# A change to a kernel

A Trainium2 kernel in Tile for eight cores. Each change is traced through the code before it is run; then its result is given, and at the end why.

## The inputs

From the reference program:

~~~python
D_MODEL = 1024
BATCH = 1
SEQ = 1024
DEPTH = 1
MEM_LEN = 256
HEAD_DIM = 64
NSA_HEADS = 16
NSA_KV_GROUPS = 4
NSA_HPG = NSA_HEADS // NSA_KV_GROUPS
CMP_LEN = 32
CMP_STRIDE = 16
CMP_HIDDEN = 256
SEL_BLOCK = 64
SEL_TOPK = 8
WINDOW = 512
Q_BLOCK = 128
ROPE_THETA = 500000.0
ROPE_DIM = HEAD_DIM // 4
RNN_WIDTH = D_MODEL
RNN_BLOCKS = 16
RNN_BLOCK_DIM = RNN_WIDTH // RNN_BLOCKS
CONV_WIDTH = 4
RGLRU_C = 8.0
XATTN_HEADS = 4
XATTN_WIDTH = XATTN_HEADS * HEAD_DIM
D_FF = 4 * D_MODEL
N_BRANCHES = 3
RMS_EPS = 1e-6
NSA_Q = NSA_HEADS * HEAD_DIM
NSA_KV = NSA_KV_GROUPS * HEAD_DIM
NSA_GATES = NSA_HEADS * 3
IN_WIDTHS = (NSA_Q, NSA_KV, NSA_KV, NSA_KV, NSA_KV, NSA_KV, NSA_KV, NSA_GATES,
             RNN_WIDTH, RNN_WIDTH, XATTN_WIDTH, N_BRANCHES * D_MODEL)
D_IN = sum(IN_WIDTHS)
kernel_name = "hybrid_nsa_rglru_gated_block"
~~~

The reference program's inputs, by name, type and shape, before any split over the cores:

~~~text
x: bfloat16 [1, 1024, 1024]
mem: bfloat16 [1, 256, 1024]
g_mix: bfloat16 [1, 1024]
w_in: bfloat16 [1, 1024, 7984]
cmp_pos_k: bfloat16 [1, 32, 64]
cmp_pos_v: bfloat16 [1, 32, 64]
w_cmp_k1: bfloat16 [1, 2048, 256]
w_cmp_k2: bfloat16 [1, 256, 64]
w_cmp_v1: bfloat16 [1, 2048, 256]
w_cmp_v2: bfloat16 [1, 256, 64]
conv_w: bfloat16 [1, 4, 1024]
conv_b: bfloat16 [1, 1024]
w_rg_a: bfloat16 [1, 16, 64, 64]
b_rg_a: bfloat16 [1, 1024]
w_rg_i: bfloat16 [1, 16, 64, 64]
b_rg_i: bfloat16 [1, 1024]
rg_lambda: bfloat16 [1, 1024]
g_mem: bfloat16 [1, 1024]
w_mem_kv: bfloat16 [1, 1024, 512]
w_xo: bfloat16 [1, 256, 1024]
w_o: bfloat16 [1, 1024, 1024]
g_mlp: bfloat16 [1, 1024]
w_up: bfloat16 [1, 1024, 4096]
w_down: bfloat16 [1, 4096, 1024]
g_final: bfloat16 [1024]
~~~

## The kernel

This version passes the check below. Parts that the changes do not touch are left out, as marked.

~~~python
import numpy as np
import ml_dtypes
from concourse import mybir, bass
D_MODEL, SEQ, HD = 1024, 1024, 64
BF, F32, F32R = mybir.dt.bfloat16, mybir.dt.float32, mybir.dt.float32r
ACT = mybir.ActivationFunctionType
ALU = mybir.AluOpType
AX = mybir.AxisListType
NEG = -1.0e30
EPS = 1e-6
OFF_KC, OFF_VC, OFF_KS, OFF_VS, OFF_KW, OFF_VW = 1024, 1280, 1536, 1792, 2048, 2304
OFF_G, OFF_XR, OFF_GR, OFF_QX, OFF_M = 2560, 2608, 3632, 4656, 4912
K = 1024
def input_shard_spec():
    ch = (None, ("core_a", "core_b", "hbm"))
    return {
        "conv_w": (None, None, ("core_a", "core_b", "hbm")),
        "conv_b": ch, "b_rg_a": ch, "b_rg_i": ch, "rg_lambda": ch,
        "w_rg_a": (None, ("core_a", "core_b", "hbm"), None, None),
        "w_rg_i": (None, ("core_a", "core_b", "hbm"), None, None),
    }
def make_tables():
    inv = 1.0 / (500000.0 ** (np.arange(0, 16, 2, dtype=np.float32) / np.float32(16)))
    def angles(pos):
        ang = pos.astype(np.float32)[:, None] * inv[None, :].astype(np.float32)
        return np.cos(ang).astype(np.float32), np.sin(ang).astype(np.float32)
    b = lambda a: a.astype(ml_dtypes.bfloat16)
    c, s = angles(np.arange(SEQ))
    rope = np.stack([np.concatenate([c, c], 1).T, np.concatenate([-s, s], 1).T]).astype(np.float32)
# ... lines 30 to 37 left out
    for h in range(2):
        tf[h, :, 0:128] = np.eye(128)
        tf[h, :63, 128:160] = np.concatenate([cc, cc, -cs, cs], 1)
        tf[h, :, 160:416] = (np.arange(16)[None, :] < np.arange(16)[:, None]).astype(np.float32).reshape(1, 256)
        for j in range(4):
            t = (2 * j + h) * 128 + q
            keys = 2 * j * 128 + np.arange(256)
            tb[h, :, j * 256:(j + 1) * 256] = np.where(keys[None, :] <= t[:, None], 0.0, NEG)
            n = np.arange(64)
            ok = (16 * n[None, :] + 31 <= t[:, None]) & (n[None, :] < 63)
            tb[h, :, 1536 + j * 64:1600 + j * 64] = np.where(ok, 0.0, NEG)
            if j >= 2:
                keys = (2 * j - 4) * 128 + np.arange(256)
                tb[h, :, 1024 + (j - 2) * 256:1280 + (j - 2) * 256] = np.where(keys[None, :] > t[:, None] - 512, 0.0, NEG)
                sblk = np.arange(16)
                cur = (t // 64)[:, None]
                forced = (sblk == 0)[None, :] | (sblk[None, :] == cur) | (sblk[None, :] == cur - 1)
                future = sblk[None, :] * 64 > t[:, None]
                o = 416 + (j - 2) * 32
                tf[h, :, o:o + 16] = np.where(forced | future, 0.0, 1.0)
                tf[h, :, o + 16:o + 32] = np.where(forced, 1e30, np.where(future, -1e30, 0.0))
            else:
                npad = np.maximum(511 - t, 0)
                tf[h, :, 480 + 2 * j] = np.where(npad > 0, 0.0, -NEG)
                tf[h, :, 481 + 2 * j] = npad
    hot = np.zeros((16, 1024), np.float32)
    for i in range(16):
        hot[i, i * 64:(i + 1) * 64] = 1.0
    return dict(rope=rope, rm=rm, tf=tf, tb=b(tb), hot=hot, idb=b(np.eye(128, dtype=np.float32)))
def kernel(tc, ins, outs):
    nc = tc.nc
    GROUPS = [list(range(8))]
# ... lines 70 to 73 left out
    V, S, PE, P = nc.vector, nc.scalar, nc.tensor, nc.gpsimd
    SP = nc.sync
    w_in = ins["w_in"][0].rearrange("(k p) f -> p k f", p=128)
    with tc.sbuf_pool(name="big", bufs=1) as big, tc.psum_pool(name="ps", bufs=2) as pp, tc.psum_pool(
            name="p1", bufs=1) as p1:
        def T(off, shape, dt, name):
            return big.tile(shape, dt, name=name, offset=int(off))
        def psA(dt=F32, shape=(128, 1024)):
            return pp.tile(list(shape), dt, name="psA", tag="A")
        def psB(dt=F32, shape=(128, 512)):
            return pp.tile(list(shape), dt, name="psB", tag="B")
        def psC(dt=F32, shape=(128, 512)):
            return p1.tile(list(shape), dt, name="psC", tag="C")
        def psO(dt=F32, shape=(128, 512)):
            return p1.tile(list(shape), dt, name="psO", tag="O")
        so = [int(186.75 * K)]
        def small(shape, dt, name):
            n = int(np.prod(shape[1:])) * (2 if dt == BF else 4)
            n = (n + 31) // 32 * 32
            t = T(so[0], shape, dt, name)
            so[0] += n
            assert so[0] <= 212480, (name, so[0])
            return t
        def half_tiles(ap):
            return ap.rearrange("p (j h t) -> p j h t", h=2, t=128)[:, :, bass.ds(hf, 1), :].rearrange("p j h t -> p (j h) t")
        x = ins["x"][0]
        xt = [T((64 + 2 * t) * K, [128, 1024], BF, f"x{t}") for t in range(8)]
        idb = small([128, 128], BF, "idb")
        gmix = small([128, 8], BF, "gmix")
        wcb = T(116 * K, [128, 8, 128], BF, "wcb")
# ... lines 104 to 106 left out
        SP.dma_start(out=xt[0][:], in_=x[0:128, :])
        S.dma_start(out=idb[:], in_=tab["idb"][:, :])
        S.dma_start(out=gmix[:], in_=ins["g_mix"][0].rearrange("(k p) -> p k", p=128))
        for t in range(1, 4):
# ... lines 111 to 121 left out
        CR = T(166.5 * K, [128, 1024], F32, "CR")
        SR = T(170.5 * K, [128, 1024], F32, "SR")
# ... lines 124 to 161 left out
        SP.dma_start(out=kts[64:80, :].bitcast(F32), in_=tab["hot"][:, :])
        memt = [T((182.75 + 2 * i) * K, [128, 1024], BF, f"mem{i}") for i in range(2)]
        for i in range(2):
            SP.dma_start(out=memt[i][:], in_=ins["mem"][0, i * 128:(i + 1) * 128, :])
        gmem = small([128, 8], BF, "gmem")
        SP.dma_start(out=gmem[:], in_=ins["g_mem"][0].rearrange("(k p) -> p k", p=128))
# ... lines 168 to 178 left out
        def rsqrt_mean(out, ss, n):
            V.tensor_scalar(out=ss, in0=ss, scalar1=1.0 / 1024.0, scalar2=EPS, op0=ALU.mult, op1=ALU.add)
            P.tensor_tensor(out=out, in0=ss, in1=expo[:, 0:n], op=ALU.pow)
# ... lines 182 to 186 left out
        def stats(h):
            r = rstd[:, 4 * h:4 * h + 4]
            rsqrt_mean(r, ssq[:, 4 * h:4 * h + 4], 4)
            V.tensor_tensor(out=diag[:, 4 * h:4 * h + 4, :], in0=idf.unsqueeze(1).to_broadcast([128, 4, 128]),
                            in1=r.unsqueeze(2).to_broadcast([128, 4, 128]), op=ALU.mult)
            pr = psC()
            PE.matmul(pr[:], onesr[:], diag[:, 4 * h:4 * h + 4, :], start=True, stop=True)
            S.copy(rbc[:, h * 512:(h + 1) * 512], pr[:])
        for t in range(8):
            S.activation(junk[:], xt[t][:], ACT.Square, accum_out=ssq[:, t:t + 1])
            pt = psB(BF, (128, 8, 128))
            for k in range(8):
                PE.transpose(pt[:, k, :], xt[t][:, k * 128:(k + 1) * 128], idb[:])
            dst = xgb[:, :, t * 128:(t + 1) * 128]
            V.tensor_tensor(out=xg32[:, :, t * 128:(t + 1) * 128], in0=pt[:],
# ... lines 202 to 213 left out
        V.tensor_scalar(out=rown[:], in0=rstd[:].rearrange("p (j h) -> p j h", h=2)[:, :, bass.ds(hf, 1)].rearrange("p j h -> p (j h)"),
                        scalar1=0.5, scalar2=None, op0=ALU.mult)
        def proj(w, c0, rhs):
            ps = psA()
            for i in range(2):
                for k in range(8):
                    PE.matmul(ps[:, i * 512:(i + 1) * 512], w[:, k, c0:c0 + 128], rhs(k, i), start=(k == 0), stop=(k == 7))
            return ps
        seq = lambda k, i: xg32[:, k, i * 512:(i + 1) * 512]
        P.tensor_tensor(out=CR[:], in0=CR[:], in1=rbc[:], op=ALU.mult)
        P.tensor_tensor(out=SR[:], in0=SR[:], in1=rbc[:], op=ALU.mult)
# ... lines 225 to 233 left out
        QT = T(154 * K, [128, 4, 512], F32R, "QT")
# ... lines 235 to 238 left out
        pq = psA()
        v4 = lambda ap: ap.rearrange("p (j t) -> p j t", j=4)
        for c in range(2):
            for k in range(8):
# ... lines 243 to 277 left out
        V.tensor_scalar(out=lam[:, 3:4], in0=prf[:, 7:8], scalar1=-1.0, scalar2=0.0, op0=ALU.mult, op1=ALU.max)
        V.tensor_tensor(out=lam[:, 2:3], in0=lam[:, 2:3], in1=lam[:, 3:4], op=ALU.add)
        V.tensor_scalar(out=lam[:, 4:5], in0=lam[:, 2:3], scalar1=-4.0, scalar2=None, op0=ALU.mult)
        V.tensor_scalar(out=lam[:, 5:6], in0=lam[:, 2:3], scalar1=4.0, scalar2=None, op0=ALU.mult)
        hb = small([128, 2], F32, "hb")
        V.tensor_scalar(out=hb[:], in0=prf[:, 5:7], scalar1=0.5, scalar2=None, op0=ALU.mult)
        mss = small([128, 2], F32, "mss")
        mrs = small([128, 2], F32, "mrs")
        xm = small([128, 4], F32, "xm")
        xs = small([128, 4], F32, "xs")
        vv_ = T(152 * K, [128, 8, 128], BF, "vv_")
        def values(half):
            ps = psB(F32, (128, 4, 128))
            for tt in range(4):
                t = half * 4 + tt
                for k in range(8):
                    PE.matmul(ps[:, tt, :], xgb[:, k, t * 128:(t + 1) * 128], wv[:, k, :], start=(k == 0), stop=(k == 7))
            V.tensor_tensor(out=vv_[:, half * 4:half * 4 + 4, :], in0=ps[:],
                            in1=rstd[:, half * 4:half * 4 + 4].unsqueeze(2).to_broadcast([128, 4, 128]), op=ALU.mult)
        values(0)
        SG = T(162 * K, [128, 4, 268], F32, "SG")
# ... lines 299 to 303 left out
        V.tensor_scalar(out=SG[:], in0=SG[:], scalar1=0.5, scalar2=0.5, op0=ALU.mult, op1=ALU.add)
        kcT = small([64, 64], F32R, "kcT")
        vcb = small([64, 64], BF, "vcb")
        def fill_compress():
# ... lines 308 to 328 left out
                P.tensor_tensor(out=klo[0:64, g], in0=kcvf[0:64, h], in1=khi[0:64, g], op=ALU.subtract)
                yield 1.7
            hid = T(126 * K, [128, 2, 2, 66], F32, "hid")
            zz = lambda r, a, st, sp: PE.matmul(a, zr[r, 0:128], zr[r, 0:132].rearrange("p (a b) -> p a b", a=2), start=st, stop=sp)
            for i in (1, 0):
                ph = psB(F32, (128, 2, 66))
                rows = slice(i * 64, (i + 1) * 64)
                zz(rows, ph[:], True, False)
                n = 0
                for l in range(32):
                    for c in range(2):
                        for src in ((khi, klo) if i == 0 else (khi,)):
                            if l < 16:
                                rhs, dst = src[rows, bass.ds(l, 64, step=16)], ph[:, c, 0:64]
                            else:
                                rhs, dst = src[rows, bass.ds(16 + l, 64, step=16)], ph[:, c, 1:65]
                            PE.matmul(dst, w1[rows, l, c * 128:(c + 1) * 128], rhs, start=False, stop=False)
                            n += 1
                            if n in (32, 64, 96):
                                yield 1.3
                zz(rows, ph[:], False, True)
                V.tensor_copy(hid[:, i], ph[:])
            V.tensor_tensor(out=bia[:], in0=hid[:, :, :, 0], in1=hid[:, :, :, 64], op=ALU.add)
            hh = T(132 * K + 2112, [128, 2, 2, 64], F32, "hh")
            for i in range(2):
                V.tensor_tensor(out=hh[:, i], in0=hid[:, i, :, 1:65], in1=bia[:, i].unsqueeze(2).to_broadcast([128, 2, 64]),
                                op=ALU.add)
            h2 = T(126 * K, [128, 2, 2, 64], F32, "h2")
            V.tensor_tensor(out=h2[:], in0=hh[:], in1=hh[:], op=ALU.mult)
            V.tensor_scalar(out=h2[:], in0=h2[:], scalar1=0.044715, scalar2=1.0, op0=ALU.mult, op1=ALU.add)
            V.tensor_tensor(out=h2[:], in0=h2[:], in1=hh[:], op=ALU.mult)
            yield 0.5
            S.activation(h2[:], h2[:], ACT.Tanh, scale=0.7978845608028654)
            V.tensor_scalar(out=h2[:], in0=h2[:], scalar1=1.0, scalar2=0.5, op0=ALU.add, op1=ALU.mult)
            hidr = T(94784, [128, 2, 2, 64], F32R, "hidr")
            V.tensor_tensor(out=hidr[:], in0=h2[:], in1=hh[:], op=ALU.mult)
            yield 0.5
            pk = psB(F32, (128, 2, 64))
            for i in range(2):
# ... lines 368 to 380 left out
        RF = lambda i, nm: T(64 * K + 4160 * i, [128, 1028], F32, nm)
        RB = lambda i, nm: T(64 * K + 24960 + 2080 * i, [128, 1024], BF, nm)
        def fill_rnn():
            def proj_rnn(i, dst, o=0):
                for hlf in range(2):
                    ps = psB()
                    for k in range(8):
                        PE.matmul(ps[:], wrnn[i][:, k, :], xgb[:, k, hlf * 512:(hlf + 1) * 512], start=(k == 0), stop=(k == 7))
                    V.tensor_tensor(out=dst[:, o + hlf * 512:o + hlf * 512 + 512], in0=ps[:], in1=rbc[:, hlf * 512:hlf * 512 + 512],
                                    op=ALU.mult)
                    yield 1.7
            xr = RF(0, "xr")
            P.memset(xr[:, 0:3], 0.0)
            yield from proj_rnn(0, xr, 3)
            xc = RF(1, "xc")
            P.tensor_scalar(out=xc[:, 0:1024], in0=xr[:, 0:1024], scalar1=prf[:, 0:1], scalar2=prf[:, 4:5], op0=ALU.mult, op1=ALU.add)
            gr = RF(3, "gr")
            yield from proj_rnn(1, gr)
            th1 = RF(4, "th1")
            yield from proj_rnn(2, th1)
            for t in range(1, 4):
                V.scalar_tensor_tensor(out=xc[:, 0:1024], in0=xr[:, t:t + 1024], scalar=prf[:, t:t + 1], in1=xc[:, 0:1024],
                                       op0=ALU.mult, op1=ALU.add)
                yield 0.6
            xcb = RB(0, "xcb")
            P.tensor_copy(xcb[:], xc[:, 0:1024])
            g2 = RF(5, "g2")
            S.activation(g2[:, 0:1024], gr[:, 0:1024], ACT.Square)
            P.tensor_scalar(out=g2[:, 0:1024], in0=g2[:, 0:1024], scalar1=0.044715, scalar2=1.0, op0=ALU.mult, op1=ALU.add)
            P.tensor_tensor(out=g2[:, 0:1024], in0=g2[:, 0:1024], in1=gr[:, 0:1024], op=ALU.mult)
            yield 0.6
            th1b = T(122 * K, [128, 1024], BF, "th1b")
            S.activation(th1b[:], th1[:, 0:1024], ACT.Tanh, scale=0.5)
            yield 0.6
            S.activation(g2[:, 0:1024], g2[:, 0:1024], ACT.Tanh, scale=0.7978845608028654)
            ggb = T(120 * K, [128, 1024], BF, "ggb")
            V.scalar_tensor_tensor(out=ggb[:], in0=g2[:, 0:1024], scalar=1.0, in1=gr[:, 0:1024], op0=ALU.add, op1=ALU.mult)
            yield 0.6
            thr, thi = RF(2, "thr"), RF(3, "thi")
            for i, dst in enumerate((thr, thi)):
                for hlf in range(2):
                    ps = psB()
                    PE.matmul(ps[:], wbd[:, i, :], xcb[:, hlf * 512:(hlf + 1) * 512], start=True, stop=True)
# ... lines 424 to 432 left out
            m2 = RF(5, "m2")
            S.activation(m2[:, 0:1024], aa[:, 0:1024], ACT.Square)
            V.scalar_tensor_tensor(out=m2[:, 0:1024], in0=m2[:, 0:1024], scalar=1.0, in1=tl[:, 0:1024], op0=ALU.add, op1=ALU.mult)
            yield 0.6
            S.activation(m2[:, 0:1024], m2[:, 0:1024], ACT.Sqrt)
            yield 0.6
            V.scalar_tensor_tensor(out=m2[:, 0:1024], in0=m2[:, 0:1024], scalar=0.5, in1=xc[:, 0:1024], op0=ALU.mult, op1=ALU.mult)
            yield 0.6
            hs = RF(2, "hs")
            V.tensor_tensor_scan(out=hs[:, 0:1024], data0=aa[:, 0:1024], data1=m2[:, 0:1024], initial=0.0, op0=ALU.mult, op1=ALU.add)
            yield 1.0
            V.scalar_tensor_tensor(out=hs[:, 0:1024], in0=hs[:, 0:1024], scalar=0.25, in1=ggb[:], op0=ALU.mult, op1=ALU.mult)
            yield 0.6
            ysr = T(184.75 * K, [128, 1024], BF, "ysr")
            V.scalar_tensor_tensor(out=ysr[:], in0=th1b[:], scalar=1.0, in1=hs[:, 0:1024], op0=ALU.add, op1=ALU.mult)
            box_["ysr"] = ysr
            yield 0.6
        def fill_x():
            uT = box_["uT"]
            memT = T(132 * K, [128, 8, 256], BF, "memT")
            for i in range(2):
                S.activation(T(108 * K, [128, 1024], BF, f"mjunk{i}")[:], memt[i][:], ACT.Square, accum_out=mss[:, i:i + 1])
            rsqrt_mean(mrs[:], mss[:], 2)
            for i in range(2):
                memn = T((108 if i == 0 else 106) * K, [128, 1024], BF, f"memn{i}")
                P.tensor_scalar(out=memn[:], in0=memt[i][:], scalar1=mrs[:, i:i + 1], scalar2=None, op0=ALU.mult)
                yield 0.2
                pm = psB(BF, (128, 1024))
                for k in range(8):
                    PE.transpose(pm[:, k * 128:(k + 1) * 128], memn[:, k * 128:(k + 1) * 128], idb[:])
                V.tensor_tensor(out=memT[:, :, i * 128:(i + 1) * 128], in0=pm[:].rearrange("p (a b) -> p a b", a=8),
                                in1=gmem[:].unsqueeze(2).to_broadcast([128, 8, 128]), op=ALU.mult)
                yield 0.8
            kxT = T(96 * K, [128, 2, 256], F32R, "kxT")
            vx = T(98 * K, [128, 2, 256], BF, "vx")
            qxr = T(99 * K, [128, 256], F32, "qxr")
            qxT = T(100 * K, [128, 2, 128], F32R, "qxT")
            pq = psB()
            for k in range(8):
                PE.matmul(pq[:, 0:256], uT[:, k, :], wqx[:, k, :], start=(k == 0), stop=(k == 7))
            S.mul(qxr[:], pq[:, 0:256], 0.125)
            yield 1.0
            pk = psB()
            for c in range(2):
                for k in range(8):
                    PE.matmul(pk[:, c * 256:(c + 1) * 256], wmem[:, k, c * 128:(c + 1) * 128], memT[:, k, :],
                              start=(k == 0), stop=(k == 7))
            S.copy(kxT[:], pk[:].rearrange("p (a b) -> p a b", a=2))
            yield 1.8
            pq = psB()
            for c in range(2):
                PE.transpose(pq[:, c * 128:(c + 1) * 128], qxr[:, c * 128:(c + 1) * 128], idf)
            S.copy(qxT[:], pq[:, 0:256].rearrange("p (a b) -> p a b", a=2))
            pk = psB()
            for m in range(2):
                for k in range(8):
                    PE.matmul(pk[:, m * 256:(m + 1) * 256], memT[:, k, m * 128:(m + 1) * 128], wmem[:, k, 256:512],
                              start=(k == 0), stop=(k == 7))
            S.copy(vx[:], pk[:].rearrange("p (a b) -> p a b", a=2))
            yield 1.8
            HORD = (0, 2, 1, 3)
            pxs = T(101 * K, [128, 4, 256], BF, "pxs")
            for hp in range(2):
                px = psB(F32, (128, 2, 256))
                for i in range(2):
                    hx = HORD[2 * hp + i]
                    r = slice((hx % 2) * 64, (hx % 2) * 64 + 64)
                    PE.matmul(px[:, i, :], qxT[r, hx // 2, :], kxT[r, hx // 2, :], start=True, stop=True)
                V.tensor_reduce(out=xm[:, 2 * hp:2 * hp + 2], in_=px[:], axis=AX.X, op=ALU.max, negate=True)
                for i in range(2):
                    ii = 2 * hp + i
                    S.activation(pxs[:, ii, :], px[:, i, :], ACT.Exp, bias=xm[:, ii:ii + 1], accum_out=xs[:, ii:ii + 1])
                yield 0.8
            V.reciprocal(xs[:], xs[:])
            th2 = T(106 * K, [128, 8, 128], BF, "th2")
            for g in range(2):
                pg = psB(F32, (128, 4, 128))
                for c in range(4):
                    for k in range(8):
                        PE.matmul(pg[:, c, :], wm2[:, k, (4 * g + c) * 128:(4 * g + c + 1) * 128], uT[:, k, :], start=(k == 0), stop=(k == 7))
                S.activation(th2[:, 4 * g:4 * g + 4, :], pg[:], ACT.Tanh, scale=0.5)
                yield 1.7
            P.tensor_scalar(out=th2[:], in0=th2[:], scalar1=0.5, scalar2=0.5, op0=ALU.mult, op1=ALU.add)
            pT = psB(BF, (128, 8, 128))
            for i in range(4):
                for m in range(2):
                    PE.transpose(pT[:, i * 2 + m, :], pxs[:, i, m * 128:(m + 1) * 128], idb[:])
            pxT = T(103 * K, [128, 8, 128], BF, "pxT")
            V.tensor_copy(pxT[:], pT[:])
            yield 0.7
            po = psB()
            ox = T(105 * K, [128, 4, 64], BF, "ox")
            for i, hx in enumerate(HORD):
                for m in range(2):
                    PE.matmul(po[:, i * 64:(i + 1) * 64], pxT[:, i * 2 + m, :], vx[:, m, hx * 64:(hx + 1) * 64],
                              start=(m == 0), stop=(m == 1))
            V.tensor_tensor(out=ox[:].rearrange("p (a b) c -> p b a c", a=2), in0=po[:, 0:256].rearrange("p (b a c) -> p b a c", a=2, b=2),
                            in1=xs[:].rearrange("p (b a) -> p b a", a=2).unsqueeze(3).to_broadcast([128, 2, 2, 64]), op=ALU.mult)
            yield 0.5
            pT = psB(BF, (128, 2, 128))
            for c in range(2):
                PE.transpose(pT[:, c, :], ox[:, 2 * c:2 * c + 2, :].rearrange("p a b -> p (a b)"), idb[:])
            oxT = T(105.5 * K, [128, 2, 128], BF, "oxT")
            V.tensor_copy(oxT[:], pT[:])
            yield 0.5
            ygx = T(182.75 * K, [128, 8, 128], BF, "ygx")
            box_["ygx"] = ygx
            for g in range(2):
                py = psB(F32, (128, 4, 128))
                for c in range(4):
                    for k in range(2):
                        PE.matmul(py[:, c, :], wxo[:, k, (4 * g + c) * 128:(4 * g + c + 1) * 128], oxT[:, k, :], start=(k == 0), stop=(k == 1))
                V.tensor_tensor(out=ygx[:, 4 * g:4 * g + 4, :], in0=py[:], in1=th2[:, 4 * g:4 * g + 4, :], op=ALU.mult)
                yield 0.6
        box_ = {}
        own = pid * 128
        ysn = T(178.5 * K, [128, 4, 2, 256], BF, "ysn")
        Pb = [T((166.5 + 2 * i) * K, [128, 1024], BF, f"pb{i}") for i in range(3)]
        PTb = [T((172.5 + 2 * i) * K, [128, 8, 128], BF, f"ptb{i}") for i in range(3)]
        two = lambda shape, dt, name: [small(shape, dt, name + str(i)) for i in range(2)]
        ec = small([128, 4, 64], F32, "ec")
        pcb = small([128, 4, 64], BF, "pcb")
        pcT = small([64, 512], BF, "pcT")
        accs = [small([128, 4, 64], F32, f"acc{i}") for i in range(4)]
        tmpo = two([128, 4, 64], F32, "tmpo")
        yb = small([128, 256], BF, "yb")
        sts = [small([128, 16], F32, f"st{i}") for i in range(4)]
# ... lines 560 to 566 left out
        def qtile(j, h, kr):
            return QT[0:kr, h, j * 128:(j + 1) * 128]
        def branch(j, win):
            kt0 = 2 if (win and j == 3) else 0
            nk = 2 * (j + 1) - kt0
            keys = nk * 128
            hpt = max(1, 1024 // keys) if keys in (256, 512) else 1
            KT, kr = (ktw, 64) if win else (kts, 80 if j >= 2 else 64)
            st = sts[cnt["b"] % 4]
            cnt["b"] += 1
            masks = [(keys - 256, tb[:, j * 256:(j + 1) * 256])]
            if win and j >= 2:
                masks.append((0, tb[:, 1024 + (j - 2) * 256:1280 + (j - 2) * 256]))
            box = {}
            units = []
            for h0 in range(0, 4, hpt):
                u = cnt["u"]
# ... lines 584 to 586 left out
                def s_stage(h0=h0, pb=pb, d=d):
                    ps = d["ps"] = psA()
                    for hi in range(hpt):
                        base = hi * keys
                        for c0 in range(0, keys, 512):
                            n = min(512, keys - c0)
                            mk = [(o, a) for o, a in masks if c0 <= o < c0 + n]
                            PE.matmul(ps[:, base + c0:base + c0 + n], qtile(j, h0 + hi, kr),
                                      KT[0:kr, kt0 * 128 + c0:kt0 * 128 + c0 + n], start=True, stop=not mk)
                            for i, (o, a) in enumerate(mk):
                                PE.matmul(ps[:, base + o:base + o + 256], idb[:], a, start=False, stop=(i == len(mk) - 1))
                    V.tensor_reduce(out=st[:, h0:h0 + hpt],
                                    in_=ps[:, 0:hpt * keys].rearrange("p (a b) -> p a b", a=hpt), axis=AX.X, op=ALU.max, negate=True)
                    if win and j < 2:
                        V.tensor_scalar(out=st[:, h0:h0 + hpt], in0=st[:, h0:h0 + hpt], scalar1=tf[:, 480 + 2 * j:481 + 2 * j],
                                        scalar2=None, op0=ALU.min)
                        V.tensor_scalar(out=st[:, 12 + h0:12 + h0 + hpt], in0=st[:, h0:h0 + hpt], scalar1=0.0, scalar2=None, op0=ALU.min)
                def e_stage(h0=h0, pb=pb, d=d):
                    ps = d["ps"]
                    for hi in range(hpt):
                        S.activation(pb[:, hi * keys:(hi + 1) * keys], ps[:, hi * keys:(hi + 1) * keys], ACT.Exp,
                                     bias=st[:, h0 + hi:h0 + hi + 1], accum_out=st[:, 4 + h0 + hi:5 + h0 + hi])
                    if win and j < 2:
                        S.activation(st[:, 8 + h0:8 + h0 + hpt], st[:, 12 + h0:12 + h0 + hpt], ACT.Exp)
                def t_stage(h0=h0, pb=pb, ptb=ptb, u=u):
                    n = hpt * nk
                    pt = psC(BF, (128, 8, 128))
                    for i in range(n):
                        PE.transpose(pt[:, i, :], pb[:, i * 128:(i + 1) * 128], idb[:])
                    if u % 2:
                        S.copy(ptb[:, 0:n, :], pt[:, 0:n, :])
                    else:
                        V.tensor_copy(ptb[:, 0:n, :], pt[:, 0:n, :])
                def v_stage(h0=h0, ptb=ptb):
                    if h0 == 0:
                        box["po"] = psO(F32, (128, 4, 64))
                    po = box["po"]
                    vo = 64 if win else 0
                    for hi in range(hpt):
                        for p in range(nk):
                            PE.matmul(po[:, h0 + hi, :], ptb[:, hi * nk + p, :], vv_[:, kt0 + p, vo:vo + 64], start=(p == 0),
                                      stop=(p == nk - 1))
                def c_stage(h0=h0):
                    if h0 + hpt == 4:
                        po = box["po"]
                        sums = st[:, 4:8]
                        if win and j < 2:
                            V.scalar_tensor_tensor(out=sums, in0=st[:, 8:12], scalar=tf[:, 481 + 2 * j:482 + 2 * j], in1=sums,
                                                   op0=ALU.mult, op1=ALU.add)
                        V.tensor_scalar(out=sums, in0=sums, scalar1=1e-30, scalar2=None, op0=ALU.max)
                        V.reciprocal(sums, sums)
                        V.tensor_tensor(out=sums, in0=sums, in1=SG[:, j, bass.ds(2 if win else 1, 4, step=3)], op=ALU.mult)
                        if win:
                            to = accs[j]
                        else:
                            to = tmpo[j % 2]
                        V.tensor_tensor(out=to[:], in0=po[:], in1=sums.unsqueeze(2).to_broadcast([128, 4, 64]), op=ALU.mult)
                        if not win:
                            P.tensor_tensor(out=accs[j][:], in0=accs[j][:], in1=to[:], op=ALU.add)
                units.append([s_stage, e_stage, t_stage, v_stage, c_stage])
            return units
        def compressed(j):
            st = cst[j % 2]
            sb = sbs[j % 2]
            d = {}
            def s_stage():
                ps = d["ps"] = psB(F32, (128, 4, 64))
                PE.matmul(ps[:], idb[:], tb[:, 1536 + j * 64:1600 + j * 64].unsqueeze(1).to_broadcast([128, 4, 64]), start=True,
                          stop=False)
                for hd in range(4):
                    PE.matmul(ps[:, hd, :], qtile(j, hd, 64), kcT[:, :], start=False, stop=(hd == 3))
                V.tensor_reduce(out=st[:, 0:4], in_=ps[:], axis=AX.X, op=ALU.max, negate=True)
                if j == 0:
                    V.tensor_scalar(out=st[:, 0:4], in0=st[:, 0:4], scalar1=1e20, scalar2=None, op0=ALU.min)
            def e_stage():
                ps = d["ps"]
                for hd in range(4):
                    S.activation(ec[:, hd, :], ps[:, hd, :], ACT.Exp, bias=st[:, hd:hd + 1])
                V.scalar_tensor_tensor(out=ec[:], in0=ec[:], scalar=1.17549435e-38, in1=ec[:], op0=ALU.is_ge, op1=ALU.mult)
                V.tensor_reduce(out=st[:, 4:8], in_=ec[:], axis=AX.X, op=ALU.add)
                V.tensor_scalar(out=st[:, 4:8], in0=st[:, 4:8], scalar1=1e-30, scalar2=None, op0=ALU.max)
                V.reciprocal(st[:, 4:8], st[:, 4:8])
                V.tensor_tensor(out=ec[:], in0=ec[:], in1=st[:, 4:8].unsqueeze(2).to_broadcast([128, 4, 64]), op=ALU.mult)
                P.tensor_copy(pcb[:], ec[:])
                if j >= 2:
                    V.tensor_reduce(out=imp[:], in_=ec[:].rearrange("p a b -> p b a"), axis=AX.X, op=ALU.add)
                    V.tensor_reduce(out=vv[:], in_=imp[:].rearrange("p (a b) -> p a b", b=4), axis=AX.X, op=ALU.add)
                    V.scalar_tensor_tensor(out=vv[:], in0=imp[:, bass.ds(3, 16, step=4)], scalar=-0.5, in1=vv[:], op0=ALU.mult,
                                           op1=ALU.add)
                    V.scalar_tensor_tensor(out=vv[:, 1:16], in0=imp[:, bass.ds(3, 15, step=4)], scalar=0.5, in1=vv[:, 1:16],
                                           op0=ALU.mult, op1=ALU.add)
                    o = 416 + (j - 2) * 32
                    V.tensor_tensor(out=vv[:], in0=vv[:], in1=tf[:, o:o + 16], op=ALU.mult)
                    V.tensor_tensor(out=vv[:], in0=vv[:], in1=tf[:, o + 16:o + 32], op=ALU.add)
                    o_ = vv[:].unsqueeze(1).to_broadcast([128, 16, 16])
                    s_ = vv[:].unsqueeze(2).to_broadcast([128, 16, 16])
                    V.tensor_tensor(out=gt[:], in0=o_, in1=s_, op=ALU.is_gt)
                    V.tensor_tensor(out=eq[:], in0=o_, in1=s_, op=ALU.is_equal)
                    V.tensor_tensor(out=eq[:], in0=eq[:], in1=lt, op=ALU.mult)
                    V.tensor_tensor(out=gt[:], in0=gt[:], in1=eq[:], op=ALU.add)
                    V.tensor_reduce(out=sb[:], in_=gt[:], axis=AX.X, op=ALU.add)
                    V.tensor_scalar(out=sb[:], in0=sb[:], scalar1=7.5, scalar2=NEG, op0=ALU.is_ge, op1=ALU.mult)
            def t_stage():
                pT = psC(BF, (128, 512))
                for hd in range(4):
                    PE.transpose(pT[0:64, hd * 128:(hd + 1) * 128], pcb[:, hd, :], idb[:])
                V.tensor_copy(pcT[:], pT[0:64, :])
            def sel_stage():
                if j >= 2:
                    pT = psC()
                    PE.transpose(pT[0:16, 0:128], sb[:], idf)
                    V.tensor_copy(QT[64:80, :, j * 128:(j + 1) * 128], pT[0:16, 0:128].unsqueeze(1).to_broadcast([16, 4, 128]))
            def v_stage():
                po = psB(F32, (128, 4, 64))
                for hd in range(4):
                    PE.matmul(po[:, hd, :], pcT[:, hd * 128:(hd + 1) * 128], vcb[:], start=True, stop=True)
                to = tmpo[j % 2]
                V.tensor_tensor(out=to[:], in0=po[:],
                                in1=SG[:, j, bass.ds(0, 4, step=3)].unsqueeze(2).to_broadcast([128, 4, 64]), op=ALU.mult)
                P.tensor_tensor(out=accs[j][:], in0=accs[j][:], in1=to[:], op=ALU.add)
            return [[s_stage, e_stage, t_stage, v_stage, sel_stage]]
        def finish(j):
            def f():
                V.tensor_tensor(out=yb[:], in0=accs[j][:].rearrange("p a b -> p (a b)"), in1=SG[:, j, 12:268], op=ALU.mult)
                pT = psC(BF, (128, 2, 128))
                for c in range(2):
                    PE.transpose(pT[:, c, :], yb[:, c * 128:(c + 1) * 128], idb[:])
                V.tensor_copy(ysn[:, j], pT[:].rearrange("p a b -> p (a b)").unsqueeze(1).to_broadcast([128, 2, 256]))
            return f
        units = []
        for j in range(4):
            units += branch(j, True)
        nwin = len(units)
        sel = [branch(j, False) for j in range(4)]
        sel[1][1].append(finish(0))
        sel[2][1].append(finish(1))
        sel[2][3].append(finish(2))
        sel[3][3].append(finish(3))
        none = [[lambda: None]]
        units += (sel[0] + sel[1] + compressed(2) + none + compressed(3) + none + compressed(0) + sel[2][:1]
                  + compressed(1) + sel[2][1:] + sel[3])
        sel[1][1].pop()
        sel[2][1].append(finish(0))
        sel[2][1].pop(-2)
        sel[2][2].append(finish(1))
        n = len(units)
        ET = mybir.EngineType
        gens = dict(c=fill_compress(), r=fill_rnn(), x=fill_x())
        script = ["c"] * 9 + ["r", "c"] * 8 + ["r"] + ["x", "r"] * 40
        pos = [0]
        def filler():
            while pos[0] < len(script):
                v = next(gens[script[pos[0]]], None)
                pos[0] += 1
                if v is not None:
                    return v
            return None
        with tc.manual_schedule(engines={ET.PE, ET.DVE, ET.Activation, ET.Pool}):
            for i in range(n + 5):
                for st_, lag in ((4, 4), (0, 0), (2, 2), (1, 0), (3, 3), (5, 5)):
                    if 0 <= i - lag < n and len(units[i - lag]) > st_:
                        units[i - lag][st_]()
                budget = 1.3
                while budget > 0:
                    v = filler()
                    if v is None:
                        break
                    budget -= v
            while filler() is not None:
                pass
        ysr, ygx = box_["ysr"], box_["ygx"]
        wup = ins["w_up"][0].rearrange("(k p) f -> p k f", p=128)
        wdn = ins["w_down"][0].rearrange("(f p) d -> p f d", p=128)
        wo = T(128 * K, [128, 8, 1024], BF, "wo")
        wu = [T(8 * K * k, [128, 4096], BF, f"wu{k}") for k in range(8)]
        wd = [T(64 * K + 8 * K * f, [128, 4, 1024], BF, f"wd{f}") for f in range(8)]
        for k in range(6):
            SP.dma_start(out=wu[k][:], in_=wup[:, k, :])
        for k in range(0, 8, 4):
            SP.dma_start(out=wo[:, k:k + 4, :], in_=ins["w_o"][0].rearrange("(k p) f -> p k f", p=128)[:, k:k + 4, :])
        for k in range(6, 8):
            SP.dma_start(out=wu[k][:], in_=wup[:, k, :])
        for f in range(8):
            SP.dma_start(out=wd[f][:], in_=wdn[:, 4 * f:4 * f + 4, :])
        rcr = T(170.5 * K, [128, 8, 128], BF, "rcr")
        rcn = T(172.5 * K, [128, 8, 256], BF, "rcn")
        with tc.collective(replica_groups=GROUPS, shared_outs=[rcr[:], rcn[:]], sems=2) as co:
            a, b = co.sems
            n1 = co.remote_dma_broadcast_einops(rcr[:], ysr[:].rearrange("p (s c) -> p s c", s=8), remote_sem=a,
                                                rearrange="R p S c -> S p R c")
            n2 = co.remote_dma_broadcast_einops(rcn[:], ysn[:].rearrange("p j e c -> p (j e) c"), remote_sem=b,
                                                rearrange="R p S c -> S p R c")
            co.wait_inc(a, n1, acquire=[rcr[:]])
            co.wait_inc(b, n2, acquire=[rcn[:]])
        xo = T(146 * K, [128, 1024], BF, "xo")
        nc.sync.dma_start(out=xo[:], in_=x[bass.ds(own, 128), :])
        yT = T(144 * K, [128, 4, 2, 128], BF, "yT")
        V.tensor_tensor(out=yT[:].rearrange("p a b c -> p (a b) c"), in0=rcr[:], in1=ygx[:], op=ALU.add)
        V.tensor_tensor(out=yT[:], in0=rcn[:].rearrange("p (g e) (b c) -> p g e b c", e=2, b=2)[:, :, bass.ds(hf, 1)].rearrange(
            "p g e b c -> p g (e b) c"), in1=yT[:], op=ALU.add)
# ... lines 787 to 792 left out
        V.tensor_tensor(out=hres[:], in0=ph[:], in1=xo[:], op=ALU.add)
        ss2 = small([128, 2], F32, "ss2")
        rs2 = small([128, 2], F32, "rs2")
        vrow = T(152 * K, [128, 1024], BF, "vrow")
        S.activation(vrow[:], hres[:], ACT.Square, accum_out=ss2[:, 0:1])
        rsqrt_mean(rs2[:, 0:1], ss2[:, 0:1], 1)
        V.tensor_scalar(out=vrow[:], in0=hres[:], scalar1=rs2[:, 0:1], scalar2=None, op0=ALU.mult)
        pT = psB(BF, (128, 8, 128))
        for k in range(8):
            PE.transpose(pT[:, k, :], vrow[:, k * 128:(k + 1) * 128], idb[:])
        vT = T(154 * K, [128, 8, 128], BF, "vT")
        V.tensor_tensor(out=vT[:], in0=pT[:], in1=gmlp[:].unsqueeze(2).to_broadcast([128, 8, 128]), op=ALU.mult)
# ... lines 805 to 822 left out
        V.tensor_tensor(out=hres[:], in0=pd[:], in1=hres[:], op=ALU.add)
        S.activation(vrow[:], hres[:], ACT.Square, accum_out=ss2[:, 1:2])
        rsqrt_mean(rs2[:, 1:2], ss2[:, 1:2], 1)
        ob = T(158 * K, [128, 1024], BF, "ob")
        V.scalar_tensor_tensor(out=ob[:], in0=hres[:], scalar=rs2[:, 1:2], in1=gfb[:], op0=ALU.mult, op1=ALU.mult)
# ... lines 828 to 834 left out
~~~

## The check

Each version is built for the chip and then run in the instruction-level simulator with its race detector on. The run must end, and the outputs must be finite and agree with the reference within bounds. A version can fail by a data race, a semaphore race, a deadlock, NaN or inf, wrong values, a read of memory that it has not written, or a refusal by the build. The simulator fills memory that was never written with NaN and refuses most reads of bytes that still belong to an earlier tile. Tile gives a tile its slot at its first write; tiles of one tag take their slots in the order in which the code first writes them, while other ready work may be reordered; a deadlock over slots is found when the kernel is built. The race detector takes semaphore waits and drains, with what follows from them, as order. Queue order serves between TensorE's matmuls and transposes, except in the row-tile case below; on another engine it does not order a compute instruction's write after an earlier compute instruction's read, whatever the distance. It also counts as data races, when nothing orders them, two engines on one PSUM bank and 32-partition quadrant, reads included; two matmuls from different row tiles of one tiling mode into one bank and quadrant; and two Pool instructions in which different Q7 cores both read or both write the same 16 partitions, the cores being counted from each operand's start partition. A wait on an engine's compute instruction covers its earlier compute instructions. Most reads of SBUF or PSUM bytes last written under another tensor's name are refused, padding included.

## Change 1, to the kernel above

~~~diff
--- before.py
+++ after.py
@@ -345,7 +345,7 @@
                             PE.matmul(dst, w1[rows, l, c * 128:(c + 1) * 128], rhs, start=False, stop=False)
                             n += 1
                             if n in (32, 64, 96):
-                                yield 1.3
+                                yield 1.0
                 zz(rows, ph[:], False, True)
                 V.tensor_copy(hid[:, i], ph[:])
             V.tensor_tensor(out=bia[:], in0=hid[:, :, :, 0], in1=hid[:, :, :, 64], op=ALU.add)
@@ -401,7 +401,7 @@
             for t in range(1, 4):
                 V.scalar_tensor_tensor(out=xc[:, 0:1024], in0=xr[:, t:t + 1024], scalar=prf[:, t:t + 1], in1=xc[:, 0:1024],
                                        op0=ALU.mult, op1=ALU.add)
-                yield 0.6
+                yield 1.3
             xcb = RB(0, "xcb")
             P.tensor_copy(xcb[:], xc[:, 0:1024])
             g2 = RF(5, "g2")
@@ -449,24 +449,24 @@
             yield 0.6
         def fill_x():
             uT = box_["uT"]
-            memT = T(132 * K, [128, 8, 256], BF, "memT")
+            memT = T(178.5 * K, [128, 8, 256], BF, "memT")
             for i in range(2):
-                S.activation(T(108 * K, [128, 1024], BF, f"mjunk{i}")[:], memt[i][:], ACT.Square, accum_out=mss[:, i:i + 1])
+                S.activation(T(77 * K, [128, 1024], BF, f"mjunk{i}")[:], memt[i][:], ACT.Square, accum_out=mss[:, i:i + 1])
             rsqrt_mean(mrs[:], mss[:], 2)
+            yield 0.3
             for i in range(2):
-                memn = T((108 if i == 0 else 106) * K, [128, 1024], BF, f"memn{i}")
-                P.tensor_scalar(out=memn[:], in0=memt[i][:], scalar1=mrs[:, i:i + 1], scalar2=None, op0=ALU.mult)
-                yield 0.2
+                V.tensor_scalar(out=memt[i][:], in0=memt[i][:], scalar1=mrs[:, i:i + 1], scalar2=None, op0=ALU.mult)
+                yield 0.3
                 pm = psB(BF, (128, 1024))
                 for k in range(8):
-                    PE.transpose(pm[:, k * 128:(k + 1) * 128], memn[:, k * 128:(k + 1) * 128], idb[:])
+                    PE.transpose(pm[:, k * 128:(k + 1) * 128], memt[i][:, k * 128:(k + 1) * 128], idb[:])
                 V.tensor_tensor(out=memT[:, :, i * 128:(i + 1) * 128], in0=pm[:].rearrange("p (a b) -> p a b", a=8),
                                 in1=gmem[:].unsqueeze(2).to_broadcast([128, 8, 128]), op=ALU.mult)
-                yield 0.8
-            kxT = T(96 * K, [128, 2, 256], F32R, "kxT")
-            vx = T(98 * K, [128, 2, 256], BF, "vx")
-            qxr = T(99 * K, [128, 256], F32, "qxr")
-            qxT = T(100 * K, [128, 2, 128], F32R, "qxT")
+                yield 1.0
+            kxT = T(24 * K, [128, 2, 256], F32R, "kxT")
+            vx = T(26 * K, [128, 2, 256], BF, "vx")
+            qxr = T(27 * K, [128, 256], F32, "qxr")
+            qxT = T(28 * K, [128, 2, 128], F32R, "qxT")
             pq = psB()
             for k in range(8):
                 PE.matmul(pq[:, 0:256], uT[:, k, :], wqx[:, k, :], start=(k == 0), stop=(k == 7))
@@ -491,7 +491,7 @@
             S.copy(vx[:], pk[:].rearrange("p (a b) -> p a b", a=2))
             yield 1.8
             HORD = (0, 2, 1, 3)
-            pxs = T(101 * K, [128, 4, 256], BF, "pxs")
+            pxs = T(29 * K, [128, 4, 256], BF, "pxs")
             for hp in range(2):
                 px = psB(F32, (128, 2, 256))
                 for i in range(2):
@@ -504,7 +504,7 @@
                     S.activation(pxs[:, ii, :], px[:, i, :], ACT.Exp, bias=xm[:, ii:ii + 1], accum_out=xs[:, ii:ii + 1])
                 yield 0.8
             V.reciprocal(xs[:], xs[:])
-            th2 = T(106 * K, [128, 8, 128], BF, "th2")
+            th2 = T(20 * K, [128, 8, 128], BF, "th2")
             for g in range(2):
                 pg = psB(F32, (128, 4, 128))
                 for c in range(4):
@@ -517,11 +517,11 @@
             for i in range(4):
                 for m in range(2):
                     PE.transpose(pT[:, i * 2 + m, :], pxs[:, i, m * 128:(m + 1) * 128], idb[:])
-            pxT = T(103 * K, [128, 8, 128], BF, "pxT")
+            pxT = T(22 * K, [128, 8, 128], BF, "pxT")
             V.tensor_copy(pxT[:], pT[:])
             yield 0.7
             po = psB()
-            ox = T(105 * K, [128, 4, 64], BF, "ox")
+            ox = T(31 * K, [128, 4, 64], BF, "ox")
             for i, hx in enumerate(HORD):
                 for m in range(2):
                     PE.matmul(po[:, i * 64:(i + 1) * 64], pxT[:, i * 2 + m, :], vx[:, m, hx * 64:(hx + 1) * 64],
@@ -532,7 +532,7 @@
             pT = psB(BF, (128, 2, 128))
             for c in range(2):
                 PE.transpose(pT[:, c, :], ox[:, 2 * c:2 * c + 2, :].rearrange("p a b -> p (a b)"), idb[:])
-            oxT = T(105.5 * K, [128, 2, 128], BF, "oxT")
+            oxT = T(31.5 * K, [128, 2, 128], BF, "oxT")
             V.tensor_copy(oxT[:], pT[:])
             yield 0.5
             ygx = T(182.75 * K, [128, 8, 128], BF, "ygx")
@@ -636,12 +636,13 @@
                         V.tensor_scalar(out=sums, in0=sums, scalar1=1e-30, scalar2=None, op0=ALU.max)
                         V.reciprocal(sums, sums)
                         V.tensor_tensor(out=sums, in0=sums, in1=SG[:, j, bass.ds(2 if win else 1, 4, step=3)], op=ALU.mult)
-                        if win:
+                        first = win and j < 3
+                        if first:
                             to = accs[j]
                         else:
                             to = tmpo[j % 2]
                         V.tensor_tensor(out=to[:], in0=po[:], in1=sums.unsqueeze(2).to_broadcast([128, 4, 64]), op=ALU.mult)
-                        if not win:
+                        if not first:
                             P.tensor_tensor(out=accs[j][:], in0=accs[j][:], in1=to[:], op=ALU.add)
                 units.append([s_stage, e_stage, t_stage, v_stage, c_stage])
             return units
@@ -667,7 +668,7 @@
                 V.tensor_scalar(out=st[:, 4:8], in0=st[:, 4:8], scalar1=1e-30, scalar2=None, op0=ALU.max)
                 V.reciprocal(st[:, 4:8], st[:, 4:8])
                 V.tensor_tensor(out=ec[:], in0=ec[:], in1=st[:, 4:8].unsqueeze(2).to_broadcast([128, 4, 64]), op=ALU.mult)
-                P.tensor_copy(pcb[:], ec[:])
+                V.tensor_copy(pcb[:], ec[:])
                 if j >= 2:
                     V.tensor_reduce(out=imp[:], in_=ec[:].rearrange("p a b -> p b a"), axis=AX.X, op=ALU.add)
                     V.tensor_reduce(out=vv[:], in_=imp[:].rearrange("p (a b) -> p a b", b=4), axis=AX.X, op=ALU.add)
@@ -700,10 +701,11 @@
                 po = psB(F32, (128, 4, 64))
                 for hd in range(4):
                     PE.matmul(po[:, hd, :], pcT[:, hd * 128:(hd + 1) * 128], vcb[:], start=True, stop=True)
-                to = tmpo[j % 2]
+                to = tmpo[j % 2] if j < 3 else accs[3]
                 V.tensor_tensor(out=to[:], in0=po[:],
                                 in1=SG[:, j, bass.ds(0, 4, step=3)].unsqueeze(2).to_broadcast([128, 4, 64]), op=ALU.mult)
-                P.tensor_tensor(out=accs[j][:], in0=accs[j][:], in1=to[:], op=ALU.add)
+                if j < 3:
+                    P.tensor_tensor(out=accs[j][:], in0=accs[j][:], in1=to[:], op=ALU.add)
             return [[s_stage, e_stage, t_stage, v_stage, sel_stage]]
         def finish(j):
             def f():
@@ -718,21 +720,18 @@
             units += branch(j, True)
         nwin = len(units)
         sel = [branch(j, False) for j in range(4)]
-        sel[1][1].append(finish(0))
+        win = units
+        sel[2][0].append(finish(0))
         sel[2][1].append(finish(1))
         sel[2][3].append(finish(2))
         sel[3][3].append(finish(3))
-        none = [[lambda: None]]
-        units += (sel[0] + sel[1] + compressed(2) + none + compressed(3) + none + compressed(0) + sel[2][:1]
-                  + compressed(1) + sel[2][1:] + sel[3])
-        sel[1][1].pop()
-        sel[2][1].append(finish(0))
-        sel[2][1].pop(-2)
-        sel[2][2].append(finish(1))
+        w3 = win[7:11]
+        units = (win[:7] + sel[0] + sel[1] + compressed(2) + w3[:1] + compressed(3) + w3[1:2] + compressed(0) + w3[2:3]
+                 + compressed(1) + w3[3:] + sel[2] + sel[3])
         n = len(units)
         ET = mybir.EngineType
         gens = dict(c=fill_compress(), r=fill_rnn(), x=fill_x())
-        script = ["c"] * 9 + ["r", "c"] * 8 + ["r"] + ["x", "r"] * 40
+        script = ["c"] * 3 + ["x", "c", "c"] * 6 + ["r", "x"] * 40
         pos = [0]
         def filler():
             while pos[0] < len(script):
@@ -760,11 +759,11 @@
         wo = T(128 * K, [128, 8, 1024], BF, "wo")
         wu = [T(8 * K * k, [128, 4096], BF, f"wu{k}") for k in range(8)]
         wd = [T(64 * K + 8 * K * f, [128, 4, 1024], BF, f"wd{f}") for f in range(8)]
-        for k in range(6):
+        for k in (0, 1, 4, 5):
             SP.dma_start(out=wu[k][:], in_=wup[:, k, :])
         for k in range(0, 8, 4):
             SP.dma_start(out=wo[:, k:k + 4, :], in_=ins["w_o"][0].rearrange("(k p) f -> p k f", p=128)[:, k:k + 4, :])
-        for k in range(6, 8):
+        for k in (2, 3, 6, 7):
             SP.dma_start(out=wu[k][:], in_=wup[:, k, :])
         for f in range(8):
             SP.dma_start(out=wd[f][:], in_=wdn[:, 4 * f:4 * f + 4, :])
~~~

### Trace

1. The diff, hunk by hunk.
 - fill_compress: the yield weight goes from 1.3 to 1.0. fill_rnn: the conv yield goes from 0.6 to 1.3. Only filler pacing changes.
 - fill_x: memT moves to 178.5K and mjunk to 77K. memn goes, and memt is scaled in place by V. A yield is added.
 - fill_x scratch: kxT 24K, vx 26K, qxr 27K, qxT 28K, pxs 29K, th2 20K, pxT 22K, ox 31K, oxT 31.5K.
 - branch c_stage: window j=3 goes through tmpo[1] and adds into accs[3].
 - compressed: the pcb copy goes to V; compressed(3) writes accs[3] directly.
 - Unit order, finish placement, script and wu DMA order change.

2. Unit order. With hpt = 4, 2, 1, 1, win has 1+2+4+4 = 11 units; sel has 1, 2, 4, 4. The new list is: 0-6 win; 7 sel0; 8-9 sel1; 10 cmp2; 11 w3[0]; 12 cmp3; 13 w3[1]; 14 cmp0; 15 w3[2]; 16 cmp1; 17 w3[3]; 18-21 sel2; 22-25 sel3. So n = 26 and i runs 0 to 30. All 25 branch and compressed groups' members are present once.

3. Is accs[3] written before it is added to? compressed(3) `v_stage` is unit 12, lag 3: iteration 15, `to = ... else accs[3]`. The window add is in the c_stage of unit 17, lag 4: iteration 21. sel3 adds at 29, and finish(3) is unit 25 lag 5: iteration 30, the last trip. For j=0, the window writes at 4, sel0 adds at 11, cmp0 at 17, finish(0) at 23. For j=1, cmp1 adds at 19, finish(1) at 24. For j=2, sel2's last c_stage is at 25, finish(2) at 26. Every branch is summed before its finish.

4. Are the finish functions at index 5? Each unit has five stages and each of the four appends goes to a different unit, so index 5 meets `(5, 5)`.

5. psO has one slot. sel1's c_stage is unit 9 at iteration 13; w3[0] takes a new psO at 14. It is read by unit 17's c_stage at 21. sel2[0]'s v_stage also falls at 21, but the stage tuple runs (4,4) before (3,3). compressed uses psB, so no second psO is open in between. No slot cycle.

6. pb/ptb reuse. They are picked at branch creation from u; the picking lines are left out, but there are three of each. Assuming u % 3 for the test: unit 9 has u=13 (slot 1), unit 11 has u=7 (slot 1). Unit 9's t_stage reads pb at iteration 11 under (2,2); unit 11's e_stage writes it at 11 under (1,0), later. ptb: unit 9's v_stage is at 12, unit 11's t_stage at 13. Units 5 and 7 (slot 2), and 6 and 8 (slot 0), have the same gap of two. w3 at 11, 13, 15, 17 uses 1, 2, 0, 1, then sel2 at 18 uses 2. The code order preserves data.

7. sts are shared by win j and sel j. Closest: w3 ends with st at 21; sel3 first writes it at 22. win1's c_stage is at 6, sel1's s_stage at 8. Ordered.

8. compressed singletons. pcb: cmp2's e_stage at 10, its t_stage at 12, ahead of cmp3's e_stage in the tuple. pcT: v_stage at 13, next write at 14. The selection rows `QT[64:80, ...]` are written at 14 (j=2) and 16 (j=3); sel2 and sel3 read from 18 and 22. The V copy from F32 ec to BF pcb is SBUF to SBUF and legal.

9. memT against ysn: both are 8·256·2 = 4·2·256·2 = 4096 B at 178.5K, an exact overlap. Is memT finished before finish(0) first writes ysn at iteration 23? memT is last read in x's eighth call (vx). The script has 3 + 18 entries with six x calls, then r, x, r, x: entry 25. Each iteration takes an entry, and more while budget stays positive. The first six x weights are 0.3, 0.3, 1.0, 0.3, 1.0, 1.0, each under 1.3, so each shares an iteration with a neighbouring entry. At most about 19 iterations reach entry 25, so iteration 18 or so. ysn comes later, and Tile gives ysn its slot only at its first write.

10. memt in place: the Squares read memt first, then V scales it over identical addresses, then PE transposes it. ygx (182.75K) and ysr (184.75K) cover memt. Its last read is x call 5, before any r call; ygx comes at x call 16. Tile tracks the tile histories.

11. mjunk: bytes 78848-80896, across xt[6]/xt[7] and inside RF(3), 78016-82128. The last visible xt read is in the loop of transposes, before the schedule; gr is first written by r, after x call 1. What fill_compress holds there is left out.

12. Scratch at 20-32K: the ranges are 20-22, 22-24, 24-26, 26-27, 27-28, 28-29, 29-31, 31-31.5, 31.5-32, disjoint. They sit under wu[2] (16-24K) and wu[3] (24-32K), whose loads now follow wo, after fill_x. wu is still loaded for all of 0-7: 0,1,4,5 then 2,3,6,7. The DMA waits are made by Tile.

13. psB with ph open across yields: only x calls 3, 5, 6 take psB during the c phase, each released in its own segment. One slot of two stays free for them. x transposes go to another bank than ph, and the Trainium skill's PSUM page confines a `first_mm` clear to its own bank, so ph's accumulation survives.

14. Is c finished in time? The script now offers 15 c calls where 17 were offered. Visible yields: 2 + 3 for n in (32, 64, 96), two of 0.5, plus the 1.7 loop and left-out ones. kcT must be written by iteration 10 (before: 14) and vcb by 13. Lowering 1.3 to 1.0 puts more c calls into an iteration. The deciding lines are left out; nothing printed exceeds 15.

15. `uT = box_["uT"]` is now read after three c calls. The line that sets it is left out; no printed line contradicts it. The same holds for what lay at 178.5K before.

16. x has 17 yields and 46 calls, so ygx is set; r has 40 calls.

17. Weighing: stage order, accumulators and PSUM slots close on printed lines. The riskiest new access is memT under ysn, closed by `sel[2][0].append(finish(0))` at iteration 23 against about 18. What remains is unseen: uT, the c deadline, old tenants of moved addresses; a failure there would most likely be an unwritten or displaced read. The forecast is a pass.

Verdict before the run: it passes the check (chance of passing: 70 in 100).

### Result

The version passed the check.

## Why change 1 passed

A near version read memory that it had not written, or went out of bounds:

~~~text
concourse.bass_interp.WorkerFailure: Worker process crashed during simulation: 1 (exit code 1), 2 (exit code 1), 3 (exit code 1), 4 (exit code 1), 5 (exit code 1), 6 (exit code 1), 7 (exit code 1), 8 (exit code 1)
Worker 1 raised RuntimeError: Attempt to read data for sbuf tensor acc3_518 (id: 93) accessed memory that's uninitialized
(The other workers' errors are in this exception's `raised`, and on stderr.)
~~~

From that version to this one:

~~~diff
--- before.py
+++ after.py
@@ -637,10 +637,11 @@
                         V.reciprocal(sums, sums)
                         V.tensor_tensor(out=sums, in0=sums, in1=SG[:, j, bass.ds(2 if win else 1, 4, step=3)], op=ALU.mult)
-                        if win:
+                        first = win and j < 3
+                        if first:
                             to = accs[j]
                         else:
                             to = tmpo[j % 2]
                         V.tensor_tensor(out=to[:], in0=po[:], in1=sums.unsqueeze(2).to_broadcast([128, 4, 64]), op=ALU.mult)
-                        if not win:
+                        if not first:
                             P.tensor_tensor(out=accs[j][:], in0=accs[j][:], in1=to[:], op=ALU.add)
                 units.append([s_stage, e_stage, t_stage, v_stage, c_stage])
@@ -701,8 +702,9 @@
                 for hd in range(4):
                     PE.matmul(po[:, hd, :], pcT[:, hd * 128:(hd + 1) * 128], vcb[:], start=True, stop=True)
-                to = tmpo[j % 2]
+                to = tmpo[j % 2] if j < 3 else accs[3]
                 V.tensor_tensor(out=to[:], in0=po[:],
                                 in1=SG[:, j, bass.ds(0, 4, step=3)].unsqueeze(2).to_broadcast([128, 4, 64]), op=ALU.mult)
-                P.tensor_tensor(out=accs[j][:], in0=accs[j][:], in1=to[:], op=ALU.add)
+                if j < 3:
+                    P.tensor_tensor(out=accs[j][:], in0=accs[j][:], in1=to[:], op=ALU.add)
             return [[s_stage, e_stage, t_stage, v_stage, sel_stage]]
         def finish(j):
~~~

The new unit order puts `compressed(3)` before the last window unit of j=3, so the first touch of accs[3] changes hands. In the list `... + w3[:1] + compressed(3) + w3[1:2] + compressed(0) + w3[2:3] + compressed(1) + w3[3:] + ...`, compressed(3) is unit 12 and its `v_stage` (lag 3) runs at iteration 15. The window's accumulation runs only once `h0 + hpt == 4`, in unit 17's `c_stage` at iteration 21.

The near version kept `if win: to = accs[j]` and let `compressed` add into accs[j] unconditionally. At iteration 15 its `P.tensor_tensor(out=accs[j][:], in0=accs[j][:], ...)` therefore read accs[3] six iterations before any write, which is the message: `acc3_518` "accessed memory that's uninitialized".

This version gives the first write to the branch that comes first: `to = tmpo[j % 2] if j < 3 else accs[3]`, with the Pool add under `if j < 3:`. `first = win and j < 3` turns the j=3 window into an add. For j = 0, 1, 2 the window still writes first.

The rule, from the check's text and the message: an add that reads never-written bytes is refused, and Tile keeps dependent accesses in the order in which the code issues them; it does not supply a missing first write.

The trace in hindsight. The forecast was right, and step 3 decided it: write at 15, add at 21, sel3 add at 29, finish(3) at 30, all recounted.

Step 9, "Each iteration takes an entry", with "18 or so": the entry is right, since budget restarts at 1.3, but the count of about 19 is only a bound; the real iteration depends on left-out yields.

Step 10, "ygx comes at x call 16": true. ygx is created after the fifteenth yield, counting 1, 4, 3, 2, 2, 1, 1, 1, so call 16 is right.

Step 2 miscounts in "All 25 branch and compressed groups' members": the list holds 26 units, 22 from `branch` and four from `compressed`, as its own n = 26 says; the positions it gives are right. Steps 6, 11, 14 and 15 rested on left-out lines or a guess (u % 3, old tenants, the compress deadline, uT). The pass settles those doubts for the simulator only; on a chip, not run.

To carry over. When units that accumulate into one buffer are reordered, find for each index which contributor now runs first and check that it writes while the others add, using the lag of the stage that touches the buffer.
